# A change to a kernel

A Trainium2 kernel in raw Bass. Each change is traced through the code before it is run; then its result is given, and at the end why.

## The inputs

From the reference program:

~~~python
D_MODEL = 1024
BATCH = 1
SEQ = 512
DEPTH = 1
DEC_BATCH = 8
DEC_SEQ = 8
PAST_LEN = 1024
PAGE_SIZE = 128
N_META = 16
HEAD_DIM = 64
N_HEADS = D_MODEL // 128
N_KV = N_HEADS // 4
Q_PER_KV = N_HEADS // N_KV
WINDOW = 128
ATT_BLOCK = 128
GLA_HEADS = 4
GLA_DK = D_MODEL // 2
GLA_DV = D_MODEL
GLA_HK = GLA_DK // GLA_HEADS
GLA_HV = GLA_DV // GLA_HEADS
GLA_RANK = 16
GLA_TAU = 16.0
GLA_CHUNK = 64
N_GROUPS = 4
EXP_PER_GROUP = 8
N_EXPERTS = N_GROUPS * EXP_PER_GROUP
TOP_K = 2
D_EXPERT = D_MODEL // 4
DN_ALPHA = (2.0 * DEPTH) ** 0.25
DN_BETA = (8.0 * DEPTH) ** -0.25
EPS = 1e-5
IN_WIDTHS = (N_HEADS * HEAD_DIM, N_KV * HEAD_DIM, N_KV * HEAD_DIM, GLA_DK, GLA_DK, GLA_DV, GLA_RANK, GLA_DV, 2 * D_MODEL)
kernel_name = "hybrid_swa_gla_hmoe_decoder_step"
~~~

The reference program's inputs, by name, type and shape:

~~~text
x_prompt: float32 [1, 512, 1024]
x_sample: float32 [8, 8, 1024]
state_swa_k: float32 [1, 8, 128, 2, 64]
state_swa_v: float32 [1, 8, 128, 2, 64]
state_gla: float32 [1, 8, 4, 128, 256]
meta_tokens: float32 [16, 1024]
ln_emb_g: float32 [1024]
ln_emb_b: float32 [1024]
w_in: float32 [1, 1024, 5904]
b_gate: float32 [1, 2048]
attn_sink: float32 [1, 8]
w_alpha2: float32 [1, 16, 512]
b_alpha: float32 [1, 512]
gla_norm_g: float32 [1, 1024]
w_attn_br: float32 [1, 512, 1024]
w_gla_br: float32 [1, 1024, 1024]
w_out: float32 [1, 1024, 1024]
ln1_g: float32 [1, 1024]
ln1_b: float32 [1, 1024]
w_router_group: float32 [1, 1024, 4]
b_router_group: float32 [1, 4]
w_router_expert: float32 [1, 1024, 32]
b_router_expert: float32 [1, 32]
w_exp_gate: float32 [1, 32, 1024, 256]
w_exp_up: float32 [1, 32, 1024, 256]
w_exp_down: float32 [1, 32, 256, 1024]
ln2_g: float32 [1, 1024]
ln2_b: float32 [1, 1024]
~~~

## The kernel

This version passes the check below. Parts that the changes do not touch are left out, as marked.

~~~python
import concourse.bass as bass
from concourse import mybir
from contextlib import ExitStack
P = 128
D = 1024
KC = D // P
SEQ, NB_S, T_S, N_META = 512, 8, 8, 16
NS = NB_S * T_S
TQ = SEQ + NS
T = TQ + N_META
TILES = 5
ROWS = [P, P, P, P, NS]
ROWS_ALL = [P, P, P, P, NS + N_META]
HQ = TQ // 2
Q0 = 256
Q_COLS = [(0, Q0), (Q0, TQ - Q0)]
HA = T // 2
HEADS, N_KV, HD, WINDOW = 8, 2, 64, 128
GH, HK, HV = 4, 128, 256
# ... lines 20 to 25 stand in the diff
C_Q, C_K, C_V, C_GQ, C_GK, C_GV, C_GA, C_GR, C_GATE = 0, 512, 640, 768, 1280, 1792, 2816, 2832, 3856
MAX_PAIRS = 25
FIXED = 15
STATIC = 14
LATE = 14
# ... lines 31 to 36 left out
RING = 4
SLOT = KC * 256
PLACE = [0, 1, 2, 4, 3, 5]
# ... lines 40 to 42 left out
for _n, _w in (("ident", 128), ("tri", 128), ("ones", 128), ("scan", T), ("bias", 2048), ("sbias", 272),
               ("cmask", 64), ("smask", 64), ("bmask", 8), ("i4", 4), ("i8", 8), ("i4v", 20), ("inval", 10), ("restart", 160), ("vals", 20), ("pid", 1), ("plow", 1), ("eid", 32), ("e31", 32), ("evens", 9),
               ("iota", COLS), ("place", 128)):
# ... lines 46 to 63 left out
def job_order():
    o = []
    def turned(i):
        return [(("hT", i, 0), "A"), (("hT", i, 1), "V")]
# ... lines 68 to 71 left out
    o += [(("ga", x), "V") for x in range(2)]
# ... lines 73 to 79 left out
    o += [(("gq", g, x), "V") for g in range(GH) for x in range(2)]
    o += [(("gk", g, x), "V") for g in range(GH) for x in range(2)]
# ... lines 82 to 94 left out
    for g in range(GH):
# ... lines 96 to 120 left out
def weight_chunks():
    return ([("q0", ("q", 1, 1)), ("ga", ("ga", 1)), ("q1", ("q", 3, 1)), ("kv", ("v", 4)),
             ("gq0", ("gq", 1, 1)), ("gq1", ("gq", 3, 1)), ("gk0", ("gk", 1, 1)), ("gk1", ("gk", 3, 1))]
            + [(f"gv{x}", ("gv", x, 4)) for x in (0, 2, 3, 1)] + [(f"gr{x}", ("gr", x + 4, 1)) for x in range(4)]
            + [(n + str(y), (job, 2 * y + 1, 1)) for y in range(4)
               for n, job in (("gatesA", "gA"), ("gatesB", "gB"), ("brA", "bA"), ("brB", "bB"))])
def layout():
    at = {}
    top = 0
    for n, w in (("const", CONST_W), ("vec", VEC_W), ("lng", D), ("lnb", D), ("wrt", KC * 36), ("small", 256),
                 ("ring", (RING + 2) * SLOT), ("hT", KC * T), ("gq", GH * TQ), ("gk", GH * T), ("gv", TILES * D),
                 ("yaT", 4 * TQ), ("osb", TILES * D), ("R", 11264)):
# ... lines 133 to 145 left out
    assert gla_end <= at["R"] + 4 * (11200 - 5 * T)
    at["hlo_r"] = at["R"] + 4 * (11200 - 5 * T)
    at["hlo_ln"] = at["lng"]
    e1 = inside("R", [("qT", 4 * SEQ), ("qs", 4 * NS), ("kT", T), ("v", TILES * P), ("vm", P), ("vn", 8 * P), ("ktok", 2 * P), ("X", 0)])
    assert inside("X", [("dx", 2 * T), ("dt", 2 * T), ("den", 2 * T)]) <= top
# ... lines 151 to 153 left out
    at["gaT"] = at["yaT"]
    at["PT0"], at["PT1"], at["PT2"] = at["lng"], at["lnb"], at["sbk"]
    inside("yaT", [("rs", 4 * TQ)])
    GU, DN, mid = KC * 512 * 4, 2 * D * 4, at["ring"] + 4 * 4 * SLOT
# ... lines 158 to 163 left out
    at["wgu3"], at["wd3"], at["wd4"] = at["ring"], at["ring"] + GU, at["ring"] + GU + DN
    assert at["wd4"] + DN <= mid
    at["wgu4"], at["onepair"] = at["osb"], at["osb"] + GU
# ... lines 167 to 175 left out
    inside("osb", [("y1", TILES * D)])
# ... lines 177 to 179 left out
    at["Yt1"] = at["XT"] + 4 * KC * P
    assert at["Yt1"] + 4 * D <= at["const"] + 4 * CONST["cmask"][0]
    return at
def decoder_kernel(nc, A, O):
# ... lines 184 to 186 left out
    INDEX = {k: n for n, (k, _) in enumerate(ORDER)}
    DRAINER = dict(ORDER)
    DRAINS = {}
    for eng in "AV":
        for n, k in enumerate([k for k, e in ORDER if e == eng]):
            DRAINS[k] = n + 1
    f32r = mybir.dt.float32r
    LAST_USE = weight_chunks()
    CHUNKS = [n for n, _ in LAST_USE]
    AT = layout()
    ctx = ExitStack()
    with ctx:
        arena_base = -(-nc.sbuf_base // 32) * 32
        ctx.enter_context(nc.sbuf_tensor("arena", [P, AT["end"] // 4], f32))
        views = []
        def sb(name, shape, dt=f32):
            n = 1
            for x in shape[1:]:
                n *= x
            views.append(name)
            ap = nc.alloc_sbuf_tensor_at(f"{name}_{len(views)}", [P, n], dt, offset=arena_base + AT[name])[:, :]
            if len(shape) == 3:
                ap = ap.rearrange("p (a b) -> p a b", b=shape[2])
            if len(shape) == 4:
                ap = ap.rearrange("p (a b c) -> p a b c", b=shape[2], c=shape[3])
            return ap
        def rounded(name, shape):
            return sb(name, shape, f32r)
        def sem(name):
            return ctx.enter_context(nc.semaphore(name))
        const = sb("const", [P, CONST_W])
        vec = sb("vec", [P, VEC_W])
# ... lines 219 to 222 left out
        ident, tri, ones = cst("ident"), cst("tri"), cst("ones")
        bias = cst("bias").rearrange("p (h k c) -> p h k c", h=4, k=2)
        sbias = cst("sbias").rearrange("p (k c) -> p k c", k=2)
        lng, lnb = sb("lng", [P, D]), sb("lnb", [P, D])
# ... lines 227 to 233 stand in the diff
        gq, gk = sb("gq", [P, GH, TQ]), sb("gk", [P, GH, T])
        gq_flat = sb("gq", [P, GH * TQ])
        sg = sb("gq", [P, 8, TQ])
        gv = sb("gv", [P, TILES, D])
        yg_hi, yg_lo = rounded("gv", [P, 8, TQ]), rounded("gq", [P, 8, TQ])
        h, osb, mixT = sb("gv", [P, TILES, D]), sb("osb", [P, TILES, D]), sb("osb", [P, 8, TQ])
        h1T = sb("h1T", [P, 8, TQ])
        yaT = sb("yaT", [P, 4, TQ])
        ya_hi, ya_lo = rounded("ya_hi", [P, 4, TQ]), rounded("yaT", [P, 4, TQ])
        qs = sb("qs", [P, NB_S, 4 * T_S])
        qT, kT, v, vm = sb("qT", [P, 4, SEQ]), sb("kT", [P, T]), sb("v", [P, TILES, P]), sb("vm", [P, P])
        vn, ktok = sb("vn", [P, 8, P]), sb("ktok", [P, 2, P])
        gaT = sb("gaT", [P, T])
        dx, dt_, den = sb("dx", [P, 2, T]), sb("dt", [P, 2, T]), sb("den", [P, 2, T])
        S, PT = sb("S", [P, 3, 1024]), [sb(f"PT{n}", [P, 2, 4 * P]) for n in range(3)]
        sbk, sbv, kbT = sb("sbk", [P, 8, P]), sb("sbv", [P, 8, P]), sb("kbT", [P, 8, P])
        stat = sb("stat", [P, 3, 32])
        kem, am = sb("kem", [P, 2, 5, P]), sb("am", [P, 2, 4 * P + NS])
        Sp, s0, kes = sb("Sp", [P, 9, 256]), sb("s0", [P, 8, 256]), sb("kes", [P, 8, P])
        qz, junk = sb("qz", [P, 576]), sb("junk", [P, 256])
        sgA, sgB = sb("sgA", [P, 4, HQ]), sb("sgB", [P, 4, HQ])
        h1 = sb("h1", [P, TILES, D])
        mix_hi, mix_lo = rounded("gv", [P, 8, TQ]), rounded("osb", [P, 8, TQ])
        wo_hi = [rounded(n, [P, 2, SLOT]) for n in ("hT", "gq")]
# ... lines 258 to 263 left out
        wgu = [[sb(f"wgu{2 * n + a}", [P, 2, KC, F]) for a in range(2)] for n in range(NSLOT)]
        wd = [[sb(f"wd{2 * n + a}", [P, 2, D]) for a in range(2)] for n in range(NSLOT)]
        Xg, XT, Yt = sb("Xg", [P, NX, D]), sb("XT", [P, KC, P]), [sb("Yt", [P, D]), sb("Yt1", [P, D])]
        sil, act_, aT = sb("sil", [P, F]), sb("act", [P, F]), sb("aT", [P, 2, P])
        rowhot, onepair = rounded("rowhot", [P, 10, P]), rounded("onepair", [P, 10, 3, COLS])
# ... lines 269 to 275 stand in the diff
        lst = ctx.enter_context(nc.sbuf_tensor("lst", [1, 132], i32))
        idx = ctx.enter_context(nc.sbuf_tensor("idx", [P, 2, 2], i32))
        wsel = ctx.enter_context(nc.sbuf_tensor("wsel", [P, 1], f32))
        rs_off = [0]
        rs_base = sb("rs", [P, 4 * TQ])
# ... lines 281 to 286 left out
        for n, w in (("lg", 5 * 36), ("gmax", 5), ("gt", 20), ("gmin", 5), ("goh", 20), ("eg", 20), ("gsum", 5),
                     ("pr", 160), ("ein", 40), ("m1", 5), ("t8", 40), ("mn", 5), ("oh1", 40), ("oh2", 40), ("m2", 5),
                     ("ex", 5), ("w1", 5), ("M12", 320), ("M", 160), ("cnt", 32), ("nt", 32), ("inc", 32), ("C", 160), ("V", 160),
                     ("t320", 320), ("e10", 10), ("p10", 10), ("slot", 10), ("pair", 10), ("val", 30),
                     ("hot", 10 * COLS), ("eg1", 1), ("t9", 9), ("n9", 1)):
            R[n] = scratch(w)
        psum = [ctx.enter_context(nc.psum_tensor(f"bank{n}", [P, 512], f32)) for n in range(NBANK)]
        last_bank = psum[NBANK - 1]
        def bank(key):
            return psum[INDEX[key] % NBANK]
        h_d = nc.dram_tensor("h_spill", [TILES * P, D], f32, kind="Internal").ap()
# ... lines 298 to 303 stand in the diff
        y_sq = sem("y_sq")
        wrt_in = sem("wrt_in")
        q_in, q_high, q_split = sem("q_in"), sem("q_high"), sem("q_split")
        x_in = [sem(f"x_in{i}") for i in range(TILES)]
        const_in = sem("const_in")
# ... lines 309 to 324 left out
        w_hi = sem("w_hi")
        w_split = sem("w_split")
        lo_moved = sem("lo_moved")
# ... lines 328 to 389 left out
        block = ctx.enter_context(nc.Block())
# ... lines 391 to 397 left out
        def chunk_parts(n):
            slot = ring[:, PLACE[CHUNKS.index(n) % RING], :]
            w_in = A["w_in"][0].rearrange("(k p) n -> p k n", p=P)
            place = slot.rearrange("p (k n) -> p k n", n=256)
            y = int(n[-1]) if n[-1].isdigit() else 0
            x = 256 * y
            if n[0] == "q":
# ... lines 405 to 412 stand in the diff
                return place, [(place[:, :, P * i:P * i + P], w_in[:, :, C_GR + P * (y + 4 * i):C_GR + P * (y + 4 * i) + P])
                               for i in range(2)]
            if name in cols:
                return place, [(place, w_in[:, :, cols[name] + x:cols[name] + x + 256])]
            if name == "brB":
                return place, [(place, A["w_gla_br"][0].rearrange("(k p) n -> p k n", p=P)[:, :, x:x + 256])]
            wa = A["w_attn_br"][0].rearrange("(v t p) n -> v p t n", v=2, p=HD)
            return place[:, 0:4, :], [(place[HD * kv:HD * kv + HD, 0:4, :], wa[kv][:, :, x:x + 256]) for kv in range(2)]
# ... lines 421 to 433 stand in the diff
            lo, hi = (ring_r[:, PLACE[0], :], ring_r[:, PLACE[RING + 1], :])
            return [ap.rearrange("p (k n) -> p k n", n=256)[:, :, 0:P] for ap in (chunk("q0").rearrange("p k n -> p (k n)"), lo, hi)]
        def second_queries():
            return [ap.rearrange("p (k n) -> p k n", n=256)[:, :, P:] for ap in flat("q0")]
        def score_rows(u):
# ... lines 439 to 442 left out
        def wait_split(eng, n):
            eng.wait_ge(w_split, CHUNKS.index(n) + 1)
        wo_places = [[ring[:, OUT_PLACE[2 * x + i], :] for i in range(2)] for x in range(2)]
# ... lines 446 to 463 left out
        def wo_parts(x, kc):
            at, i, c = OUT_PLACE[2 * x + kc // 4], kc // 4, slice(kc % 4 * 512, kc % 4 * 512 + 512)
            return wo_hi[x][:, i, c], ring_r[:, at, c]
        def wait_chunk(eng, n):
            c = CHUNKS.index(n)
            total = sum(len(chunk_parts(m)[1]) for k, m in enumerate(CHUNKS[:c + 1]) if k % RING == c % RING)
            eng.wait_ge(wchunk[c % RING], 16 * total)
        @block.sync
        def _(sp):
# ... lines 473 to 479 left out
            for c, n in enumerate(CHUNKS):
                if c == 0:
                    sp.wait_ge(x_in[0], 16)
                    sp.dma_start(chunk("q0")[:, :, 0:P], A["w_q"].rearrange("(k p) n -> p k n", p=P)[:, :, 0:P])\
# ... lines 484 to 489 left out
                for place, src in chunk_parts(n)[1]:
                    sp.dma_start(place, src).then_inc(wchunk[c % RING], 16)
# ... lines 492 to 500 left out
            def gate_up_part(e, n, a, part, second=wg_in2):
                kcs = slice(4 * part, 4 * part + 4)
                for half, w in enumerate(("w_exp_gate", "w_exp_up")):
                    src = A[w][0][e, :, :].rearrange("e (p k) f -> p (e k) f", p=P)[:, kcs, :]
                    sp.dma_start(wgu[n][a][:, half, kcs], src).then_inc(second if part else wg_in[n], 16)
            def gate_up_in(e, n, a):
                for half, w in enumerate(("w_exp_gate", "w_exp_up")):
# ... lines 508 to 512 left out
            def expert(g, a):
                return slice(2 * g + a, 2 * g + a + 1)
# ... lines 515 to 532 left out
            def pair_gate_up_in(g, experts):
# ... lines 534 to 537 left out
                for part in range(0 if isinstance(g, int) else 2):
                    for a in range(2):
                        gate_up_part(experts[a], n, a, part, wg_last if isinstance(g, str) else wg_in2)
# ... lines 541 to 545 left out
            for part in range(2):
                sp.wait_ge(gu_full[0] if part else gu_half, 1)
                for a in range(2):
                    gate_up_part(expert(NSLOT, a), 0, a, part)
# ... lines 550 to 569 left out
                sp.dma_start(y1[0:r, i, :], y_d[TQ + i * P:TQ + i * P + r, :]).then_inc(y_back[i], 16)
            for i in range(TILES):
                sp.wait_ge(y_ready, i + 1)
                dst = O[0][0, i * P:i * P + P, :] if i < 4 else O[1].rearrange("b t d -> (b t) d")
                sp.dma_start(dst, y0[0:ROWS[i], i, :]).then_inc(y_out, 16)
# ... lines 575 to 582 stand in the diff
                cols = slice(i * P, i * P + ROWS_ALL[i])
                pool.wait_ge(h_hi2, i + 1)
                pool.tensor_tensor(hT_lo[:, 4:8, cols], hx[:, 4:8, cols], hT_hi[:, 4:8, cols], ALU.subtract)\
                    .then_inc(h_split2, 1)
            pool.dma_start(wrt[:, :, 0:4], A["w_router_group"][0].rearrange("(k p) n -> p k n", p=P)).then_inc(wrt_in, 16)
# ... lines 588 to 601 left out
            pool.wait_ge(qk_ready, GH)
# ... lines 603 to 616 left out
            for g in range(GH):
# ... lines 618 to 637 left out
            def hold(g):
                if not isinstance(g, int):
                    pool.sem_inc(pool_held, 1)
# ... lines 641 to 674 left out
            pool.sem_inc(loop_done, 1)
            pool.wait_ge(out_done, 16 * OUTS[0])
            pool.wait_ge(sp_out, 16 * GH)
            pool.wait_ge(s0_out, 16 * GH)
        @block.scalar
        def _(act):
# ... lines 681 to 691 left out
            def drain(key, out, in_, **kw):
                func = kw.pop("func", ACT.Copy)
                wait_full(act, key)
                act.activation(out, in_, func, **kw).then_inc(act_drained, 1)
# ... lines 696 to 717 left out
            def high(n):
                k = CHUNKS.index(n)
                wait_chunk(act, n)
                if k >= 3:
                    wait_full(act, dict(LAST_USE)["q0" if n == "kv" else CHUNKS[k - 2]])
                src, _, dst = flat(n) if k else second_queries()
                act.activation(dst, src, ACT.Copy).then_inc(w_hi, 1)
            def turned(i):
                r = ROWS_ALL[i]
                cols = slice(i * P, i * P + r)
                wait_full(act, ("hT", i, 0))
                for k in range(4):
                    ins = act.activation(hx[:, k, cols], bank(("hT", i, 0))[:, k * P:k * P + r], ACT.Identity,
                                         scale=vc("embg")[:, k:k + 1], bias=vc("embb")[:, k:k + 1])
                ins.then_inc(act_drained, 1)
                wait_job(act, ("hT", i, 0))
                act.activation(hT_hi[:, 0:4, cols], hx[:, 0:4, cols], ACT.Copy).then_inc(h_hi, 1)
            def turned_rest(i):
                cols = slice(i * P, i * P + ROWS_ALL[i])
                wait_job(act, ("hT", i, 1))
                act.activation(hT_hi[:, 4:8, cols], hx[:, 4:8, cols], ACT.Copy).then_inc(h_hi2, 1)
            def drain_q(t, x):
                key = ("q", t, x)
                if x == 0:
                    drain(key, qT[:, t, 0:Q0], bank(key)[:, 0:Q0], scale=HD ** -0.5)
# ... lines 743 to 753 left out
            std(0, 2)
            squares(3)
            high("q0")
            std(0, 4)
# ... lines 758 to 764 stand in the diff
                turned(i)
                turned_rest(i)
            drain_q(2, 0)
            drain_q(3, 0)
# ... lines 769 to 775 left out
            def logs(pair):
                for g in pair:
# ... lines 778 to 780 left out
                    for x in range(2):
                        key = ("la", g, x)
                        wait_full(act, key)
                        act.activation(dx[:, b, x * HA:x * HA + HA], bank(key)[:, 0:HA], ACT.Identity,
# ... lines 785 to 797 left out
            high("kv")
# ... lines 799 to 803 left out
            high("gq0")
            for x in range(2):
                drain(("k", x), kT[:, x * HA:x * HA + HA], bank(("k", x))[:, 0:HA])
            exps(2)
            exps(3)
            for n in ("gq1", "gk0", "gk1", "gv0", "gv2"):
                high(n)
            for x in range(2):
                drain(("kbT", x), kbT[:, 4 * x:4 * x + 4, :], bank(("kbT", x))[:, :].rearrange("p (k c) -> p k c", k=4))
            high("gv3")
            n = len(UNITS)
            for u in range(n + 2):
# ... lines 816 to 840 left out
                if u == TILES:
                    high("gv1")
            high("gr0")
# ... lines 844 to 852 left out
            def output_gate(t):
                for x in range(2):
                    drain(("gr", t, x), sg[:, t, x * HQ:x * HQ + HQ], bank(("gr", t, x))[:, 0:HQ], func=ACT.Silu)
            for g in range(GH):
                if g >= 2:
                    act.wait_ge(kes_ready, g - 1)
                drain(("keT", g, 0), kem[:, g % 2, 0:4, :], bank(("keT", g, 0))[:, :].rearrange("p (k c) -> p k c", k=4))
                r = ROWS_ALL[4]
                drain(("keT", g, 1), kem[0:r, g % 2, 4, :], bank(("keT", g, 1))[0:r, 0:P])
                if g == 0:
                    act.activation(lo_r, hT_lo[:, 0:5, :], ACT.Copy)
                    act.activation(lo_ln, hT_lo[:, 5:8, :], ACT.Copy).then_inc(lo_moved, 1)
                    act.wait_ge(lo_moved, 1)
# ... lines 866 to 869 left out
                high(("gr1", "gr2", "gr3", "gatesA0")[g])
                for i in range(5):
                    key = ("go", g, i) if i < 4 else ("gso", g)
                    r = ROWS[i]
                    drain(key, osb[0:r, i, g * HV:g * HV + HV], bank(key)[0:r, 0:HV])
                    act.wait_ge(act_drained, DRAINS[key])
                    ins = act.activation(junk[0:r, :], osb[0:r, i, g * HV:g * HV + HV], ACT.Square,
                                         accum_out=ss[0:r, 4 * i + g:4 * i + g + 1])
            ins.then_inc(ss_ready, 1)
            sample_states(GH - 1)
# ... lines 880 to 883 left out
            high("gatesB0")
            for i in range(TILES):
                cols = slice(i * P, i * P + ROWS[i])
                wait_job(act, ("yT", i, 1))
                act.activation(yg_hi[:, :, cols], sg[:, :, cols], ACT.Copy).then_inc(yg_high, 1)
            act.wait_ge(sp_out, 16 * GH)
            act.wait_ge(s0_out, 16 * GH)
            act.activation(ya_hi, yaT, ACT.Copy).then_inc(ya_high, 1)
            for y in range(4):
                if y:
                    high(f"gatesB{y}")
                for name, dst, o in (("gA", sgA, 0), ("gB", sgB, 8)):
                    for n in range(4):
# ... lines 897 to 899 left out
                        drain((name, m, x), dst[:, n, :], bank((name, m, x))[:, 0:HQ], func=ACT.Sigmoid,
                              bias=vc("bgate")[:, o + m:o + m + 1])
                    high(f"br{name[1]}{y}")
                if y < 3:
                    high(f"gatesA{y + 1}")
# ... lines 905 to 908 left out
            def mixed_high(i):
                cols = slice(i * P, i * P + ROWS[i])
# ... lines 911 to 922 left out
            for i in range(TILES + 1):
                if i:
                    r = ROWS[i - 1]
                    for x in range(2 if i < TILES else 0):
                        drain(("h1T", i - 1, x), h1T[:, 4 * x:4 * x + 4, (i - 1) * P:(i - 1) * P + r],
# ... lines 928 to 984 left out
        def _(dve):
# ... lines 986 to 1000 left out
            def drain(key, out, in_):
                wait_full(dve, key)
                dve.tensor_copy(out, in_).then_inc(dve_drained, 1)
# ... lines 1004 to 1019 left out
            def low(n):
                dve.wait_ge(w_hi, CHUNKS.index(n) + 1)
                src, dst, high = flat(n) if n != "q0" else second_queries()
                dve.tensor_tensor(dst, src, high, ALU.subtract).then_inc(w_split, 1)
            def turned(i):
                r = ROWS_ALL[i]
                wait_full(dve, ("hT", i, 1))
                cols = slice(i * P, i * P + r)
                for k in range(4):
                    ins = dve.tensor_scalar(hx[:, 4 + k, cols], bank(("hT", i, 1))[:, k * P:k * P + r],
                                            vc("embg")[:, 4 + k:5 + k], vc("embb")[:, 4 + k:5 + k], ALU.mult, ALU.add)
                ins.then_inc(dve_drained, 1)
            def turned_rest(i):
                cols = slice(i * P, i * P + ROWS_ALL[i])
                dve.wait_ge(h_hi, i + 1)
                dve.tensor_tensor(hT_lo[:, 0:4, cols], hx[:, 0:4, cols], hT_hi[:, 0:4, cols], ALU.subtract)\
# ... lines 1036 to 1038 left out
            src, dst, high = first_queries()
            dve.tensor_tensor(dst, src, high, ALU.subtract).then_inc(q_split, 1)
# ... lines 1041 to 1043 left out
            measured(2)
            normalise(0, h, 2, ROWS_ALL[2]).then_inc(xn_ready, 1)
            measured(4)
            centred(3).then_inc(xn_ready, 1)
            low("q0")
# ... lines 1049 to 1061 stand in the diff
                dve.wait_ge(log_ready, g + 1)
                link(dve.scalar_tensor_tensor(dx[:, b, :], dx[:, b, :], 0.0, dt_[:, b, :], ALU.min, ALU.subtract))
                link(dve.tensor_tensor_scan(dt_[:, b, :], cst("scan"), dx[:, b, :], 0.0, ALU.mult, ALU.add))
                bp = dt_[:, b, 0:SEQ].rearrange("p (c t) -> p c t", t=CH)
                dve.tensor_tensor(dx[:, b, 0:SEQ].rearrange("p (c t) -> p c t", t=CH), bp,
                                  bp[:, :, 31:32].broadcast_to([P, NCH, CH]), ALU.subtract)
                dve.tensor_tensor(dx[:, b, TQ:T], dt_[:, b, TQ:T], dt_[:, b, TQ + 7:TQ + 8].broadcast_to([P, N_META]),
# ... lines 1069 to 1071 left out
            def apply_decay(g):
# ... lines 1073 to 1076 left out
                dve.tensor_copy(fin[:, g, 16:17], dt_[:, b, T - 1:T])
# ... lines 1078 to 1084 left out
            low("kv")
# ... lines 1086 to 1090 left out
            low("gq0")
            for i in range(TILES):
                r = ROWS_ALL[i]
                drain(("v", i), v[0:r, i, :], bank(("v", i))[0:r, 0:P])
            apply_decay(2)
            apply_decay(3)
            low("gq1")
            dve.wait_ge(qk_ready, GH)
            dve.wait_ge(ln_in, 32)
            for n, dst, w in (("gq", gq, HQ), ("gk", gk, HA)):
                for g in range(GH):
                    for x in range(2):
# ... lines 1103 to 1105 left out
                        dve.scalar_tensor_tensor(c, bank(key)[:, 0:w], HK ** -0.5 if n == "gq" else 1.0, c, ALU.mult,
# ... lines 1107 to 1109 left out
                    if g % 2:
                        low({("gq", 1): "gk0", ("gq", 3): "gk1", ("gk", 1): "gv0", ("gk", 3): "gv2"}[(n, g)])
            dve.wait_ge(spilled, 16 * TILES)
            def gla_values(x, tiles):
                for i in tiles:
                    r = ROWS_ALL[i]
                    drain(("gv", x, i), gv[0:r, i, 256 * x:256 * x + 256], bank(("gv", x, i))[0:r, 0:256])
            gla_values(0, range(TILES))
            drain(("ktok", 0), ktok[:, 0, :], bank(("ktok", 0))[:, 0:P])
            drain(("ktok", 1), ktok[0:NS, 1, :], bank(("ktok", 1))[0:NS, 0:P])
            low("gv3")
            n = len(UNITS)
            for u in range(n + 3):
                if u < n:
# ... lines 1124 to 1127 left out
                    for kv in range(2):
                        key = ("s", u, kv)
                        wait_full(dve, key)
                        if kind == "p":
                            lo = 0 if a else WINDOW - N_META
                            ins = dve.tensor_tensor(rows[:, 2 * kv:2 * kv + 2, :],
                                                    bank(key)[:, :].rearrange("p (k c) -> p k c", k=2)[:, :, lo:256],
                                                    bias[:, 2 * kv + hb, :, lo:256], ALU.add)
# ... lines 1136 to 1163 left out
                if u == TILES + 1:
                    low("gv1")
                w = u - 3
                if 0 <= w < n:
                    kind, a, hb = UNITS[w]
                    src = bank(("o", w))
                    if kind == "p":
                        drain(("o", w), yaT[:, 2 * hb:2 * hb + 2, a * P:a * P + P],
# ... lines 1172 to 1179 left out
            low("gr0")
# ... lines 1181 to 1184 left out
            for g in range(GH):
# ... lines 1186 to 1198 left out
                for x in range(2):
                    half = slice(64 * x, 64 * x + 64)
# ... lines 1201 to 1236 left out
                low(("gr1", "gr2", "gr3", "gatesA0")[g])
# ... lines 1238 to 1241 left out
            for i in range(TILES):
                r = ROWS[i]
                ov = osb[0:r, i, :].rearrange("p (g c) -> p g c", g=GH)
                dve.tensor_tensor(ov, ov, rr[0:r, 4 * i:4 * i + 4].rearrange("p (g c) -> p g c", c=1)
                                  .broadcast_to([r, GH, HV]), ALU.mult).then_inc(y_norm, 1)
# ... lines 1247 to 1249 left out
            low("gatesB0")
# ... lines 1251 to 1258 left out
            for i in range(TILES):
                cols = slice(i * P, i * P + ROWS[i])
# ... lines 1261 to 1264 left out
            def out_low(x):
                for i in range(2):
                    dve.wait_ge(wo_high, 2 * x + i + 1)
                    dve.tensor_tensor(ring_r[:, OUT_PLACE[2 * x + i], :], wo_places[x][i], wo_hi[x][:, i, :], ALU.subtract)\
                       .then_inc(wo_split, 1)
            for y in range(4):
                low(f"brA{y}")
                low(f"brB{y}")
# ... lines 1273 to 1277 left out
                if y < 3:
                    low(f"gatesA{y + 1}")
# ... lines 1280 to 1290 left out
                if y < 3:
                    low(f"gatesB{y + 1}")
            def mixed_low(i):
                cols = slice(i * P, i * P + ROWS[i])
# ... lines 1295 to 1406 left out
            link(dve.tensor_tensor(R["slot"], R["p10"], R["e10"], ALU.add))
            link(dve.tensor_scalar(R["pair"], R["slot"], 63.5, 1.0 / P, ALU.subtract, ALU.mult))
            link(dve.tensor_scalar(R["pair"], R["pair"], ROUND, ROUND, ALU.add, ALU.subtract))
            link(dve.scalar_tensor_tensor(R["p10"], R["pair"], -float(P), R["slot"], ALU.mult, ALU.add))
# ... lines 1411 to 1419 left out
            for n in range(2):
                dve.tensor_tensor(rowhot[:, 5 * n:5 * n + 5, :], cst("place").rearrange("p (c n) -> p c n", c=1)
# ... lines 1422 to 1443 left out
            dve.sem_inc(dve_drained, 1)
# ... lines 1445 to 1453 left out
            dve.sem_inc(list_ready, 1)
# ... lines 1455 to 1497 left out
            for i in range(TILES + 1):
                if i < TILES:
                    r = ROWS[i]
                    dve.wait_ge(y_back[i], 32)
                    for x in range(2):
                        half = slice(512 * x, 512 * x + 512)
# ... lines 1504 to 1520 left out
        def _(pe):
            def open_bank(key):
                n = INDEX[key]
                if n >= NBANK:
                    wait_job(pe, ORDER[n - NBANK][0])
                return bank(key)
            def full(ins):
                ins.then_inc(psum_full, 1)
            phase = {"lo": lambda k: hT_lo[:, k, :]}
# ... lines 1530 to 1534 left out
            def feature_job(key, w, cols, lo, n):
                bk = open_bank(key)
                m = cols.stop - cols.start
                for kc in range(KC):
                    ins = split_product(bk[0:m, 0:n], (w[0][:, kc, cols], w[1][:, kc, cols]),
                                        (hT_hi[:, kc, lo:lo + n], phase["lo"](kc)[:, lo:lo + n]), kc == 0, kc == KC - 1)
                full(ins)
            def token_job(key, w, cols, i):
                bk = open_bank(key)
                r = ROWS_ALL[i]
                t = slice(i * P, i * P + r)
                for kc in range(KC):
                    ins = split_product(bk[0:r, 0:cols.stop - cols.start], (hT_hi[:, kc, t], phase["lo"](kc)[:, t]),
                                        (w[0][:, kc, cols], w[1][:, kc, cols]), kc == 0, kc == KC - 1)
                full(ins)
            pe.wait_ge(const_in, 16 * 2)
            def turn(i):
                r = ROWS_ALL[i]
                pe.wait_ge(xn_ready, i + 1)
                for x in range(2):
                    bk = open_bank(("hT", i, x))
                    for k in range(4):
                        c = (4 * x + k) * P
                        ins = pe.transpose(bk[:, k * P:k * P + r], h[0:r, i, c:c + P], ident[0:r, 0:r])
                    full(ins)
            def query_job(t, x):
                feature_job(("q", t, x), parts(f"q{t // 2}"), slice(t % 2 * P, t % 2 * P + P), *Q_COLS[x])
# ... lines 1562 to 1568 stand in the diff
                pe.wait_ge(h_split2, n)
            turn(0)
            turn(1)
            pe.wait_ge(q_split, 1)
            wait_turned(2)
            query_job(0, 0)
            turn(2)
            wait_split(pe, "q0")
            query_job(1, 0)
            turn(3)
            turn(4)
            wait_split(pe, "q1")
# ... lines 1581 to 1590 stand in the diff
                query_job(t, 1)
            decay_job(2)
            decay_job(3)
            wait_split(pe, "kv")
            w = parts("kv")
            for x in range(2):
                feature_job(("k", x), w, slice(0, P), x * HA, HA)
            for i in range(TILES):
                token_job(("v", i), w, slice(P, 2 * P), i)
            for n, wd_ in (("gq", HQ), ("gk", HA)):
                for g in range(GH):
                    if g % 2 == 0:
                        wait_split(pe, f"{n}{g // 2}")
                        w = parts(f"{n}{g // 2}")
                    for x in range(2):
                        feature_job((n, g, x), w, slice(g % 2 * P, g % 2 * P + P), x * wd_, wd_)
            def gla_values(x, tiles):
                wait_split(pe, f"gv{x}")
                for i in tiles:
                    token_job(("gv", x, i), parts(f"gv{x}"), slice(0, 256), i)
            gla_values(0, range(TILES))
            wait_job(pe, ("k", 1))
            full(pe.transpose(open_bank(("ktok", 0))[:, 0:P], kT[:, 384:512], ident[:, :]))
            full(pe.transpose(open_bank(("ktok", 1))[0:NS, 0:P], kT[:, SEQ:TQ], ident[:, :]))
            pe.wait_ge(state_in, 32)
            for x in range(2):
                bk = open_bank(("kbT", x))
                for b in range(4):
                    ins = pe.transpose(bk[:, b * P:b * P + P], sbk[:, 4 * x + b, :], ident[:, :])
                full(ins)
            def scores(u):
                kind, a, hb = UNITS[u]
                bks = [open_bank(("s", u, kv)) for kv in range(2)]
                if kind == "p":
                    for x in range(2):
                        c = x * 256
                        for kv in range(2):
                            rows = slice(HD * kv, HD * kv + HD)
# ... lines 1629 to 1633 left out
                            if a and x:
                                full(ins)
                        for kv in range(0 if a else 2):
                            rows = slice(HD * kv, HD * kv + HD)
                            q = qT[rows, 2 * hb + x, a * P:a * P + P]
                            ins = pe.matmul(bks[kv][:, c + P - N_META:c + P], q, kT[rows, TQ:T], start=True, stop=True)
                            if x:
                                full(ins)
                else:
                    for bb in range(4):
                        s = 4 * a + bb
                        for kv in range(2):
                            rows, t = slice(HD * kv, HD * kv + HD), slice(32 * bb, 32 * bb + 32)
                            pe.matmul(bks[kv][t, 0:P], qs[rows, s, :], kbT[rows, s, :], start=True, stop=True)
                        for kv in range(2):
                            rows, t = slice(HD * kv, HD * kv + HD), slice(32 * bb, 32 * bb + 32)
                            ins = pe.matmul(bks[kv][t, P:P + T_S], qs[rows, s, :],
                                            kT[rows, SEQ + T_S * s:SEQ + T_S * s + T_S], start=True, stop=True)
                            if bb == 3:
                                full(ins)
            def turn(u):
                kind, a, _ = UNITS[u]
                pe.wait_ge(p_norm, u + 1)
                for kv in range(2):
                    bk = open_bank(("pT", u, kv))
# ... lines 1659 to 1670 left out
                    full(ins)
            def values(u):
                kind, a, _ = UNITS[u]
                wait_job(pe, ("pT", u, 1))
                bk = open_bank(("o", u))
                halves = [slice(HD * kv, HD * kv + HD) for kv in range(2)]
                if kind == "p":
                    for x in range(2):
                        c = x * 256
                        for kv, d in enumerate(halves):
# ... lines 1681 to 1685 left out
                        for kv, d in enumerate(halves):
                            pt = PT[u % 3][:, kv, :]
                            ins = pe.matmul(bk[d, x * P:x * P + P], v[:, a, d], pt[:, c + P:c + 2 * P], start=False, stop=True)
                else:
                    for bb in range(4):
                        s, t = 4 * a + bb, slice(32 * bb, 32 * bb + 32)
                        for kv, d in enumerate(halves):
                            pe.matmul(bk[d, t], sbv[:, s, d], PT[u % 3][:, kv, 32 * bb:32 * bb + 32], start=True, stop=False)
                        for kv, d in enumerate(halves):
                            ins = pe.matmul(bk[d, t], vn[0:T_S, s, d], PT[u % 3][0:T_S, kv, P + 32 * bb:P + 32 * bb + 32],
                                            start=False, stop=True)
                full(ins)
# ... lines 1698 to 1700 left out
            for u in range(n + 3):
                if u < n:
                    scores(u)
                if u in BETWEEN:
                    gla_values(BETWEEN[u][0], BETWEEN[u][1:])
                if 0 <= u - 2 < n:
# ... lines 1707 to 1713 stand in the diff
                feature_job(("gr", t, x), parts(f"gr{t % 4}"), slice(t // 4 * P, t // 4 * P + P), x * HQ, HQ)
            for g in range(GH):
                b = g % 2
                wait_job(pe, ("gk", g, 1))
                bk = open_bank(("keT", g, 0))
                for i in range(4):
                    ins = pe.transpose(bk[:, i * P:i * P + P], gk[:, g, i * P:i * P + P], ident[:, :])
                full(ins)
                full(pe.transpose(open_bank(("keT", g, 1))[0:NS + N_META, 0:P], gk[:, g, SEQ:T], ident[:, :]))
                bk = open_bank(("att", g))
# ... lines 1724 to 1727 left out
                full(pe.matmul(bk[0:NS, 256:320], gk[:, g, SEQ:TQ], gq[:, g, SEQ:TQ], start=True, stop=True))
                wait_job(pe, ("keT", g, 1))
                gcol = slice(g * HV, g * HV + HV)
                for c in range(-1, NCH):
                    bk = open_bank(("U", g, c))
# ... lines 1733 to 1737 left out
                        ins = pe.matmul(bk[:, 0:HV], kem[r:r + 64, b, c // 2, :], gv[r:r + 64, c // 2, gcol], start=True,
                                        stop=True)
                    full(ins)
                    for _, t, x in beside_after(g, c):
# ... lines 1742 to 1749 stand in the diff
                wait_job(pe, ("U", g, -1))
                for i in range(4):
                    bk = bank(("go", g, i))
                    pe.wait_ge(state_scaled, 7 * g + 2 * i + 1)
# ... lines 1754 to 1757 left out
                    full(ins)
                pe.wait_ge(s0_in, 16 * (g + 1))
                pe.wait_ge(kes_ready, g + 1)
                bk = open_bank(("gso", g))
# ... lines 1762 to 1766 left out
                full(ins)
                for x in range(2):
                    for y in (x, x + 2):
                        open_bank(("sU", g, y))
                    for s in range(2):
                        for y in (x, x + 2):
# ... lines 1773 to 1775 left out
                            if s:
                                full(ins)
# ... lines 1778 to 1780 left out
            for i in range(TILES):
                r = ROWS[i]
                pe.wait_ge(y_norm, i + 1)
                for x in range(2):
                    bk = open_bank(("yT", i, x))
                    for k in range(4):
                        c = (4 * x + k) * P
                        ins = pe.transpose(bk[:, k * P:k * P + r], osb[0:r, i, c:c + P], ident[0:r, 0:r])
                    full(ins)
            for y in range(4):
                blocks = [(m, x, slice(m % 2 * P, m % 2 * P + P)) for m in (2 * y, 2 * y + 1) for x in range(2)]
                for n in ("A", "B"):
                    wait_split(pe, f"gates{n}{y}")
                    for m, x, cols in blocks:
                        feature_job(("g" + n, m, x), parts(f"gates{n}{y}"), cols, x * HQ, HQ)
                for n, (high, low), nk in (("A", (ya_hi, ya_lo), 4), ("B", (yg_hi, yg_lo), 8)):
# ... lines 1797 to 1801 left out
                    wh, wl = parts(f"br{n}{y}")
                    for m, x, cols in blocks:
                        bk = open_bank(("b" + n, m, x))
                        t = slice(x * HQ, x * HQ + HQ)
                        for kc in range(nk):
                            ins = split_product(bk[:, 0:HQ], (wh[:, kc, cols], wl[:, kc, cols]),
                                                (high[:, kc, t], low[:, kc, t]), kc == 0, kc == nk - 1)
                        full(ins)
            wait_job(pe, ("bB", 7, 1))
            pe.wait_ge(wrt_in, 16 * 2)
            def mix_job(x, i):
                bk = open_bank(("mix", x, i))
                r = ROWS[i]
                cols = slice(i * P, i * P + r)
# ... lines 1816 to 1818 left out
                for kc in range(KC):
                    ins = split_product(bk[0:r, :], (mix_hi[:, kc, cols], mix_lo[:, kc, cols]), wo_parts(x, kc), kc == 0,
                                        kc == KC - 1)
                full(ins)
            def router_job(i):
                wait_job(pe, ("h1T", i, 0))
                wait_job(pe, ("h1T", i, 1))
                bk = open_bank(("rt", i))
                r = ROWS[i]
                for kc in range(KC):
                    ins = pe.matmul(bk[0:r, 0:36], h1T[:, kc, i * P:i * P + r], wrt[:, kc, :], start=(kc == 0),
                                    stop=(kc == KC - 1))
                full(ins)
            mix_job(0, 0)
            for i in range(TILES + 1):
# ... lines 1834 to 1839 left out
                if i:
# ... lines 1841 to 1846 left out
                    for x in range(2):
                        bk = open_bank(("h1T", j, x))
# ... lines 1849 to 1851 left out
                        full(ins)
# ... lines 1853 to 1860 left out
            full(pe.matmul(open_bank(("cnt",))[:, 0:32], ones, by_expert[:, :, TILES - 1], start=True, stop=True))
            bk = open_bank(("pos",))
            pe.matmul(bk[:, 0:160], tri, R["M"], start=True, stop=False)
            full(pe.matmul(bk[:, 0:160], ones, R["C"], start=False, stop=True))
            run_on(16)
            bk = open_bank(("tbl",))
# ... lines 1867 to 1870 left out
            full(ins)
# ... lines 1872 to 1879 left out
            full(pe.matmul(last_bank[0:1, P:2 * P], R["eg1"], ident, start=True, stop=True))
            wait_job(pe, ("tbl",))
            run_on(12)
            def turn_x(g):
# ... lines 1884 to 1888 left out
                for k in range(KC):
                    ins = pe.transpose(psum[k // 4][:, k % 4 * P:k % 4 * P + P], Xg[:, m, k:D:KC], ident)
                ins.then_inc(xt_full, 1)
            def gate_up(g):
# ... lines 1893 to 1897 left out
                for kc in range(KC):
                    if kc == KC // 2 and isinstance(g, str):
                        pe.wait_ge(wg_last, 64)
                    elif kc == KC // 2 and not isinstance(g, int):
                        pe.wait_ge(wg_in2, g * 64 + (128 - 64 * FIXED))
                    if kc == KC // 2 and isinstance(g, int) and g == NSLOT:
                        pe.wait_ge(wg_in2, 64)
                    for a in range(2):
                        t = slice(64 * a, 64 * a + 64)
                        ins = pe.matmul(bk[t, :].rearrange("p (h f) -> p h f", h=2), XT[:, kc, t], wgu[n][a][:, :, kc, :],
                                        start=(kc == 0), stop=(kc == KC - 1))
                    if isinstance(g, int) and g == 0 and kc == KC // 2 - 1:
# ... lines 1910 to 1916 left out
            def down(g):
# ... lines 1918 to 1922 left out
                for half in range(2):
                    for kc in range(2):
                        for a in range(2):
                            t = slice(64 * a, 64 * a + 64)
                            ins = pe.matmul(psum[5 + half][t, :], aT[:, kc, t], wd[n][a][:, kc, 512 * half:512 * half + 512],
                                            start=(kc == 0), stop=(kc == 1))
# ... lines 1929 to 1967 left out
def constants():
# ... lines 1969 to 1977 left out
    scan = np.ones(T)
# ... lines 1979 to 2010 left out
    place = np.zeros(P)
    place[row], place[64 + row] = at, 64 + at
    put("place", np.tile(place, (P, 1)))
# ... lines 2014 to 2019 left out
_INS = ["x_prompt", "x_sample", "state_swa_k", "state_swa_v", "state_gla", "meta_tokens", "ln_emb_g", "ln_emb_b", "w_in",
        "w_alpha2", "w_attn_br", "w_gla_br", "w_out", "ln1_g", "ln1_b", "w_router_group", "w_router_expert", "w_exp_gate",
        "w_exp_up", "w_exp_down", "ln2_g", "ln2_b"]
_OUTS = [(1, SEQ, D), (NB_S, T_S, D), (1, 1, WINDOW, N_KV, HD), (1, 1, WINDOW, N_KV, HD), (1, 1, GH, HK, HV),
         (1, NB_S, WINDOW, N_KV, HD), (1, NB_S, WINDOW, N_KV, HD), (1, NB_S, GH, HK, HV)]
def kernel(**inputs):
# ... lines 2026 to 2033 left out
    arrays["w_q"] = _np.ascontiguousarray(_np.asarray(inputs["w_in"])[0, :, 0:512].reshape(D, 2, 4, HD)
# ... lines 2035 to 2040 left out
    put("ssink", _np.tile(_np.repeat(sink.reshape(2, 4), T_S, axis=1), (1, 4)).T)
    put("balpha", _np.asarray(inputs["b_alpha"])[0].reshape(4, P).T)
    put("bgate", _np.asarray(inputs["b_gate"])[0].reshape(16, P).T)
    put("normg", _np.asarray(inputs["gla_norm_g"])[0].reshape(8, P).T)
    put("embg", _np.asarray(inputs["ln_emb_g"]).reshape(8, P).T)
    put("embb", _np.asarray(inputs["ln_emb_b"]).reshape(8, P).T)
    put("ln1g", _np.asarray(inputs["ln1_g"])[0].reshape(8, P).T)
    put("ln1b", _np.asarray(inputs["ln1_b"])[0].reshape(8, P).T)
# ... lines 2049 to 2052 left out
    A = {n: nc.dram_tensor(f"in_{n}", a.shape, _mybir.dt.from_np(a.dtype), kind="ExternalInput").ap()
         for n, a in arrays.items()}
    O = [nc.dram_tensor(f"out_{i}", shape, _mybir.dt.float32, kind="ExternalOutput").ap()
         for i, shape in enumerate(_OUTS)]
# ... lines 2057 to 2059 left out
~~~

## The check

Each version is built for the chip and then run in the instruction-level simulator with its race detector on. The run must end, and the outputs must be finite and agree with the reference within bounds. A version can fail by a data race, a semaphore race, a deadlock, NaN or inf, wrong values, a read of memory that it has not written, or a refusal by the build. The simulator fills memory that was never written with NaN and refuses most reads of bytes that still belong to an earlier tile.

## Change 1, to the kernel above

~~~diff
--- before.py
+++ after.py
@@ -20,6 +20,7 @@
 CH = 64
 NCH = SEQ // CH
 RANK = 16
+RANK_COLS = 32
 N_EXP, N_GRP, EPG, F = 32, 4, 8, 256
 EPS = 1e-5
 ALPHA = 2.0 ** 0.25
@@ -227,7 +228,7 @@
         wrt = sb("wrt", [P, KC, 36])
         small = sb("small", [P, 256])
         ring = sb("ring", [P, RING + 2, SLOT])
-        hx = sb("osb", [P, KC, T])
+        hx, hT_first = sb("osb", [P, KC, T]), sb("hT", [P, KC, T])
         ring_r = rounded("ring", [P, RING + 2, SLOT])
         hT_hi, hT_lo = rounded("hT", [P, KC, T]), rounded("osb", [P, KC, T])
         lo_r, lo_ln = rounded("hlo_r", [P, 5, T]), rounded("hlo_ln", [P, 3, T])
@@ -269,7 +270,7 @@
         w_high = ctx.enter_context(nc.sbuf_tensor("w_high", [P, 10], f32r))
         tbi = ctx.enter_context(nc.sbuf_tensor("tbi", [P, 2, COLS], i32))
         tbw = ctx.enter_context(nc.sbuf_tensor("tbw", [P, COLS], f32))
-        w2 = ctx.enter_context(nc.sbuf_tensor("w2", [RANK, GH * HK], f32))
+        w2 = ctx.enter_context(nc.sbuf_tensor("w2", [P, GH * HK], f32))
         y0, y1, junk2 = sb("y0", [P, TILES, D]), sb("y1", [P, TILES, D]), sb("junk2", [P, D])
         late_hot = sb("late_hot", [P, TQ])
         half_sum, late_tok = small[:, 226:236].rearrange("p (i c) -> p i c", c=2), small[:, 236:237]
@@ -298,6 +299,7 @@
         h1_d = nc.dram_tensor("h1_rows", [TQ, D], f32, kind="Internal").ap()
         y_d = nc.dram_tensor("expert_rows", [2 * TQ, D], f32, kind="Internal").ap()
         w2_in = sem("w2_in")
+        pads_zero = sem("pads_zero")
         h_scaled = sem("h_scaled")
         xn_ready = sem("xn_ready")
         y_sum = sem("y_sum")
@@ -405,8 +407,8 @@
                 src = A["w_q"].rearrange("(k p) n -> p k n", p=P)[:, :, x:x + 256]
                 return place, [(place, src)] if x else [(place[:, :, P:], src[:, :, P:])]
             if n == "ga":
-                place = slot[:, 0:KC * RANK].rearrange("p (k n) -> p k n", n=RANK)
-                return place, [(place, w_in[:, :, C_GA:C_GA + RANK])]
+                place = slot[:, 0:KC * RANK_COLS].rearrange("p (k n) -> p k n", n=RANK_COLS)
+                return place, [(place[:, :, 0:RANK], w_in[:, :, C_GA:C_GA + RANK])]
             cols = {"kv": C_K, "gq": C_GQ, "gk": C_GK, "gv": C_GV, "gatesA": C_GATE, "gatesB": C_GATE + D}
             name = n if n == "kv" else n[:-1]
             if name == "gr":
@@ -421,13 +423,11 @@
         def chunk(n):
             return chunk_parts(n)[0]
         def flat(n):
-            w = KC * RANK if n == "ga" else 4 * 256 if n[:3] == "brA" else SLOT
+            w = 4 * 256 if n[:3] == "brA" else SLOT
             c, high = PLACE[CHUNKS.index(n) % RING], PLACE[RING + (1 if n == "q0" else CHUNKS.index(n) % 2)]
-            if n == "ga":
-                return ring[:, c, 0:w], ring_r[:, c, 0:w], ring_r[:, c, w:2 * w]
             return ring[:, c, 0:w], ring_r[:, c, 0:w], ring_r[:, high, 0:w]
         def parts(n):
-            w = RANK if n == "ga" else 256
+            w = 256
             _, low, high = flat(n)
             return [ap.rearrange("p (k n) -> p k n", n=w) for ap in (high, low)]
         def first_queries():
@@ -575,8 +575,12 @@
             sp.wait_ge(y_out, 16 * TILES)
         @block.gpsimd
         def _(pool):
+            pool.memset(chunk("ga")[:, :, RANK:], 0.0)
+            pool.memset(w2[:, :], 0.0).then_inc(pads_zero, 1)
             wait_inputs(pool)
-            pool.dma_start(w2[:, :], A["w_alpha2"][0]).then_inc(w2_in, 16)
+            pool.wait_ge(pads_zero, 1)
+            for j in range(4):
+                pool.dma_start(w2[32 * j:32 * j + RANK, :], A["w_alpha2"][0]).then_inc(w2_in, 16)
             pool.dma_start(lng, A["ln_emb_g"].partition_broadcast(P)).then_inc(ln_in, 16)
             pool.dma_start(lnb, A["ln_emb_b"].partition_broadcast(P)).then_inc(ln_in, 16)
             for i in range(TILES):
@@ -758,7 +762,8 @@
             drain_q(0, 0)
             turned(2)
             turned_rest(2)
-            high("ga")
+            wait_chunk(act, "ga")
+            act.sem_inc(w_hi, 1)
             high("q1")
             drain_q(1, 0)
             for i in (3, 4):
@@ -1049,13 +1054,14 @@
             normalise(0, h, 4, ROWS_ALL[4]).then_inc(xn_ready, 1)
             turned(2)
             turned_rest(2)
-            low("ga")
+            dve.wait_ge(w_hi, CHUNKS.index("ga") + 1)
+            dve.sem_inc(w_split, 1)
             low("q1")
             for i in (3, 4):
                 turned(i)
                 turned_rest(i)
             for x in range(2):
-                drain(("ga", x), gaT[0:RANK, x * HA:x * HA + HA], bank(("ga", x))[0:RANK, 0:HA])
+                drain(("ga", x), gaT[:, x * HA:x * HA + HA], bank(("ga", x))[:, 0:HA])
             dve.wait_ge(tables_in, 16)
             def decay(g):
                 b = g % 2
@@ -1562,7 +1568,7 @@
             def decay_job(g):
                 for x in range(2):
                     bk = open_bank(("la", g, x))
-                    full(pe.matmul(bk[:, 0:HA], w2[0:RANK, g * P:g * P + P], gaT[0:RANK, x * HA:x * HA + HA], start=True,
+                    full(pe.matmul(bk[:, 0:HA], w2[:, g * P:g * P + P], gaT[:, x * HA:x * HA + HA], start=True,
                                    stop=True))
             def wait_turned(n):
                 pe.wait_ge(h_split, n)
@@ -1581,10 +1587,18 @@
             query_job(2, 0)
             query_job(3, 0)
             wait_turned(5)
+            pe.wait_ge(pads_zero, 1)
             for x in range(2):
-                feature_job(("ga", x), parts("ga"), slice(0, RANK), x * HA, HA)
+                bk = open_bank(("ga", x))
+                t = slice(x * HA, x * HA + HA)
+                for kc in range(KC):
+                    for n, part in enumerate((hT_first, hx)):
+                        j = (2 * kc + n) % 4
+                        ins = pe.matmul(bk[32 * j:32 * j + RANK_COLS, 0:HA], chunk("ga")[:, kc, :], part[:, kc, t],
+                                        start=(kc < 2), stop=(kc >= KC - 2))
+                full(ins)
             wait_job(pe, ("ga", 1))
-            pe.wait_ge(w2_in, 16)
+            pe.wait_ge(w2_in, 16 * 4)
             decay_job(0)
             decay_job(1)
             for t in range(4):
@@ -1707,7 +1721,8 @@
                     turn(u - 2)
                 if 0 <= u - 3 < n:
                     values(u - 3)
-            phase["lo"] = lambda k: lo_r[:, k, :] if k < 5 else lo_ln[:, k - 5, :]
+            def moved_low(k):
+                return lo_r[:, k, :] if k < 5 else lo_ln[:, k - 5, :]
             def output_gate(t, x):
                 pe.wait_ge(lo_moved, 1)
                 wait_split(pe, f"gr{t % 4}")
@@ -1742,8 +1757,9 @@
                         if g:
                             output_gate(t, x)
                         else:
-                            pe.wait_ge(lo_moved, 1)
                             gla_values(t, (x,))
+                if g == 0:
+                    phase["lo"] = moved_low
                 for i in range(4):
                     bk = open_bank(("go", g, i))
                     pe.matmul(bk[:, 0:HV], am[:, b, i * P:i * P + P], gv[:, i, gcol], start=True, stop=False)
~~~

### Trace

1. Hunks in order.
   - `RANK_COLS = 32` is added.
   - `hT_first` is an fp32 view of `hT`.
   - `w2` grows from 16 to 128 partitions.
   - Semaphore `pads_zero` is new.
   - The `ga` place becomes `[P, 8, 32]`, with DMA into columns 0:16. `flat` and `parts` lose their `ga` case.
   - Pool gets two memsets, a wait, and four `w2` DMAs.
   - ACT's `high("ga")` becomes `wait_chunk` plus `sem_inc(w_hi)`.
   - DVE's `low("ga")` becomes a wait plus `sem_inc(w_split)`. The `ga` drain covers 128 partitions.
   - `decay_job` contracts over 128 rows.
   - The PE `ga` job becomes fp32 matmuls in four column groups, and the `w2_in` wait becomes 64.
   - The switch of `phase["lo"]` moves to the end of g = 0's state loop, and one `lo_moved` wait goes.

2. Arithmetic of the new `ga` job. `j = (2 * kc + n) % 4` runs kc=0: 0,1; kc=1: 2,3; kc=2: 0,1; kc=7: 2,3. Each group j gets four matmuls: the first has `start` (kc 0 or 1), the last has `stop` (kc 6 or 7). Do four open groups in one bank clear each other? Outputs are `bk[32*j:32*j+32, 0:296]`, exactly one quadrant each. The Trainium skill's PSUM page limits a first matmul's clearing to the bank times the quadrants it writes, so the groups stay independent. Different column tiles may also share a bank on disjoint partitions. 296 fp32 is below 512.

3. Operands. Stationary is `chunk("ga")[:, kc, :]`, fp32 [128, 32]; moving is fp32 [128, 296]. Both have the same dtype and contract over 128 partitions, with output starts 0/32/64/96. The sample `scores` code already writes 32-partition outputs at such starts. Legal.

4. Does `hx` still hold the full activations, which would count the high part twice? `hT_lo` is `rounded("osb", ...)`, the same bytes as `hx`. The DVE and Pool subtractions write `hT_lo[:, ..., cols]` over `hx`. `wait_turned(5)` stands ahead of the job and waits `h_split` and `h_split2` at 5, so by then `osb` is the low part and `hT` the high part. Their sum against an unrounded fp32 weight is the wanted product.

5. Recombination. Group j leaves partial sums in rows 32j..32j+15, and rows 32j+16..32j+31 come from the zero weight columns. `w2[32 * j:32 * j + RANK]` repeats the matrix four times over zeros, so `decay_job` adds the four partials. `gaT` is already `sb("gaT", [P, T])`, and the drain writes all 128 rows for both halves (592 columns). No row contracted is unwritten.

6. Who writes the weight bytes before PE reads them? Columns 0:16 come by DMA: ACT `wait_chunk(act, "ga")`, then `w_hi` becomes 2, DVE waits `w_hi` 2 and makes `w_split` 2, and PE's `wait_split(pe, "q1")` at 3 covers it. Columns 16:32 come from the Pool memset. The increment sits on the second memset; each Q7 core handles Pool instructions in order, so all-core completion of the second includes the first. `pe.wait_ge(pads_zero, 1)` covers PE. The DMA and the memset are unordered, but their columns are disjoint: 0:16 against 16:32 of each 32.

7. `w2`: the memset and the DMAs overlap in rows, and `pool.wait_ge(pads_zero, 1)` stands between them. Four DMAs add 16 each and PE waits `16 * 4`, the full total, so no partial completion can satisfy it. The wait cannot hang, since both memsets precede it and depend on nothing printed.

8. Slot reuse. `ga` is chunk 1, slot `PLACE[1]` = 1, and it now fills 256 of 2048 columns. The old version held its low and high copies in the same 256 columns, so no new bytes are touched. The next tenant is `gq1` (chunk 5). SP's wait before it is in lines left out; the key `("ga", 1)` in `weight_chunks` is unchanged, and the job still ends with `full(ins)` after both parts.

9. Can ACT's bare `sem_inc(w_hi, 1)` overtake `high("q0")` and let DVE's `low("q0")` start early? A sequencer increment is no completion signal, so a chain is needed. Before it, ACT runs `turned_rest(2)`, whose `wait_job(act, ("hT", 2, 1))` needs DVE's `turned(2)`. On DVE that stands after `low("q0")`, which itself waited `w_hi` at 1. So the first increment was consumed before the second is issued. `high("q1")` follows on the same queue and brings 3.

10. The same question for DVE's `sem_inc(w_split, 1)` and PE's wait at 1 for `q0`. DVE first waits `w_hi` at 2, which ACT gives only after `dve_drained` counted `turned(2)`. That instruction follows `low("q0")` on DVE, a strict FIFO queue per the Trainium skill, so `low("q0")` has finished and its increment came first. PE's wait for `q1` at 3 then needs `low("q1")`. The counts stay 1, 2, 3, and none is missing that would starve a later `wait_split`.

11. `high` and high slots. `high("q1")` (k=2) has no extra wait and writes `PLACE[4]`; `kv` writes `PLACE[5]` after q0's last use. No printed call to `flat("ga")`, `parts("ga")` or `high("ga")` remains, so the missing special case is not reached.

12. `gaT` shares `yaT`. The wider write adds partitions 16..127. The next writers are the `("o", w)` drains; PE's `decay_job` reads precede the `o` matmuls in PE order, and the drains wait for those. Whether an unseen start-up view uses `yaT` cannot be told from the printed lines.

13. `phase["lo"]`. In g = 0 `gla_values(t, (x,))` now reads `hT_lo` in `osb` rather than the moved copy. Is `osb` overwritten meanwhile? ACT's copies into `lo_r` and `lo_ln` only read it. The printed overwriters are drains of `("go", 0, i)` and `("gso", 0)` into `osb`, each behind `wait_full`. PE issues those matmuls after the c loop from -1 to 7, and matmuls complete in program order, so all late value jobs have read `osb` by then. Removing the wait is therefore harmless.

14. For g ≥ 1 `output_gate` keeps `pe.wait_ge(lo_moved, 1)` before reading `moved_low`, and the gate jobs come later on PE. The switch happens within g = 0, before any `output_gate`.

15. Space. `w2` keeps 2048 bytes per partition, since a tensor on fewer partitions reserves its bytes on all 128. `hT_first` is an alias. One more semaphore is used; the total is not printed.

16. Forecast. No printed line leaves an access or count uncovered. The riskiest new access is PE's read of the interleaved DMA and memset columns, closed by `wait_split(pe, "q1")` and `pe.wait_ge(pads_zero, 1)`. Next are the bare increments, closed by the `("hT", 2, 1)` chain. The version is expected to pass.

Verdict before the run: it passes the check (chance of passing: 85 in 100).

### Result

The version read memory that it had not written, or went out of bounds.

~~~text
RuntimeError: Attempt to read data for sbuf tensor hT_9_57 (id: 15) accessed memory that's potentially conflicting with
  - hT_11_59 (line 208, 
~~~

## Trying a fix

The message says that a read through `hT_9_57` meets bytes held by `hT_11_59`; it is cut after "line 208," and names no reading instruction. `sb` appends `len(views)` to each name. Counting const, vec, lng, lnb, wrt, small, ring, osb gives 8, so `hT_9` is the new `hT_first`; ring is 10 and `hT_11` is `hT_hi`. ACT writes the high part through `hT_hi` in `turned` and `turned_rest`, and the new PE `ga` loop reads it through `hT_first`. The address is right and the waits hold, but the bytes belong to the tensor that wrote them last. The same loop has the same slip with `hx`, since DVE and Pool last wrote `osb` through `hT_lo`. The repair must read fp32 through the writing tensors. Casting the access patterns of `hT_hi` and `hT_lo` does so without another tensor or copy, leaving the f32r views for the other jobs.

~~~diff
--- before.py
+++ after.py
@@ -229,5 +229,5 @@
         small = sb("small", [P, 256])
         ring = sb("ring", [P, RING + 2, SLOT])
-        hx, hT_first = sb("osb", [P, KC, T]), sb("hT", [P, KC, T])
+        hx = sb("osb", [P, KC, T])
         ring_r = rounded("ring", [P, RING + 2, SLOT])
         hT_hi, hT_lo = rounded("hT", [P, KC, T]), rounded("osb", [P, KC, T])
@@ -1593,7 +1593,7 @@
                 t = slice(x * HA, x * HA + HA)
                 for kc in range(KC):
-                    for n, part in enumerate((hT_first, hx)):
+                    for n, part in enumerate((hT_hi, hT_lo)):
                         j = (2 * kc + n) % 4
-                        ins = pe.matmul(bk[32 * j:32 * j + RANK_COLS, 0:HA], chunk("ga")[:, kc, :], part[:, kc, t],
+                        ins = pe.matmul(bk[32 * j:32 * j + RANK_COLS, 0:HA], chunk("ga")[:, kc, :], part[:, kc, t].bitcast(f32),
                                         start=(kc < 2), stop=(kc >= KC - 2))
                 full(ins)
~~~

Both moving operands now name the tensors that wrote the bytes, while the cast keeps them fp32 beside the fp32 weight. No count, wait or address changes, and one alias goes. The main risk is `bitcast`, which no printed line uses: it may be missing or may give the cast pattern another owner. Next come faults hidden so far, behind the `ga` job, such as the bare increments or the later switch of `phase["lo"]`. Chance of passing: 72 in 100.

The patched version passed the check.

The run confirms that reading through `hT_hi` and `hT_lo` with `.bitcast(f32)` passes the check; the patched version was not run on a chip. Bytes, dtype and waits are as before, so the patch only quiets the check and gives up nothing but an alias. The `hx` half was not run alone. The count that gives `hT_9` passes over left-out lines 219 to 222, assuming that they add no view.

## Why change 1 failed

The check "refuses most reads of bytes that still belong to an earlier tile", and each `sb` view is a tensor of its own. Before the change, printed reads of the rounded halves went through `hT_hi` and `hT_lo`, the views that wrote them.

By the code a chip would not be harmed by this: both views start at `AT["hT"]`, and `wait_turned(5)` puts PE behind `h_split` and `h_split2` (not run on a chip).

The trace in hindsight. Step 4 went wrong. It found that `hT_lo` is "the same bytes as `hx`" and that `hT` holds the high part, then closed on byte content and the order given by `wait_turned(5)`. It never asked under which tensor name those bytes had last been written. Step 15 passed `hT_first` off with "is an alias", looking only at space. Step 16 named the interleaved `ga` columns as the riskiest access, and its sentence that no printed line leaves an access uncovered is false for the reads through `hT_first`.

The printed code was enough: `hT_first` appears only in its declaration and in the PE loop, so nothing printed writes through it. The older `hx` reads, such as `hx[:, 4:8, cols]` in Pool's subtraction, take columns last written as `hx`, before `hT_lo` covers them; the new read comes after.

Steps 2, 3, 5, 7 and 9 recount correctly.

To carry over. When a change adds a second named view over an existing buffer, check that the bytes read through it were last written through that same name; matching addresses and semaphores do not satisfy this simulator. A bitcast of the writing view kept the name here.
